# A change to a kernel

A Trainium2 kernel in raw Bass. Each change is traced through the code before it is run; then its result is given, and at the end why.

## The inputs

From the reference program:

~~~python
D_MODEL = 1024
BATCH = 1
SEQ = 256
DEPTH = 1
CHUNK = 64
N_META = 16
N_HEADS = 8
HEAD_DIM = 64
V_HEAD_DIM = 2 * HEAD_DIM
ATT_QK = N_HEADS * 2 * HEAD_DIM
ATT_V = N_HEADS * V_HEAD_DIM
CONV_CH = D_MODEL
CONV_K = 31
D_FF = 2816
FFN_CONV_K = 3
QB = 128
NEG_INF = -1e30
IN_COLS = 2 * ATT_QK + ATT_V + 2 * CONV_CH + 2 * D_MODEL
N_MEM = 256
EPS = 1e-6
NEG = -1e30
A_HEADS = 16
A_HEAD_DIM = 64
A_WIDTH = A_HEADS * A_HEAD_DIM
MOBA_BLOCK = 256
MOBA_TOPK = 3
MOBA_Q_CHUNK = 32
ROPE_THETA = 10000.0
B_HEADS = 8
B_KEY_DIM = 128
B_VAL_DIM = D_MODEL // B_HEADS
B_KEY_WIDTH = B_HEADS * B_KEY_DIM
B_VAL_WIDTH = B_HEADS * B_VAL_DIM
HGRN_CHUNK = 64
X_HEADS = 4
X_HEAD_DIM = D_MODEL // X_HEADS
FFN_HIDDEN = ((8 * D_MODEL + 3 * 256 - 1) // (3 * 256)) * 256
IN_WIDTHS = (A_WIDTH, A_WIDTH, A_WIDTH, B_KEY_WIDTH, B_KEY_WIDTH, B_VAL_WIDTH, B_VAL_WIDTH, D_MODEL, D_MODEL)
IN_WIDTH = A_WIDTH * 3 + B_KEY_WIDTH * 2 + B_VAL_WIDTH * 2 + D_MODEL * 2
def setup_inputs(seed=0):
    out = dict(first_inputs(seed))
    for name, value in second_inputs(seed + 1).items():
        if name != "x":
            out[name + "_2"] = value
    return out
def setup_inputs(seed=0):
    import zlib
    import numpy as np
    out = dict(_drawn_inputs(seed))
    spreads = {}
    factors = {'lambda_k1': 3.355,
     'lambda_q2': 3.542,
     'conv_dw_b': 3.691,
     'conv_ln_b': 6.857,
     'ffn_dw_b': 3.499,
     'norm_mix_g_2': 5.071,
     'hgrn_lb_logits_2': 3.103,
     'hgrn_norm_g_2': 8.0,
     'norm_x_g_2': 8.0,
     'norm_mem_g_2': 8.0,
     'norm_ffn_g_2': 16.42,
     'final_norm_g_2': 7.768}
    for name, (base, spread) in spreads.items():
        noise = np.random.default_rng([zlib.crc32(name.encode()), seed]).standard_normal(out[name].shape)
        drawn = base * np.exp(spread * noise) if base else spread * noise
        out[name] = __import__('jax').numpy.asarray(drawn.astype(out[name].dtype))
    for name, factor in factors.items():
        out[name] = (out[name] * factor).astype(out[name].dtype)
    return out
~~~

## The kernel

This version passes the check below. Parts that the changes do not touch are left out, as marked.

~~~python
from contextlib import ExitStack
import concourse.bass as bass
from concourse import mybir
F32 = mybir.dt.float32
F32R = mybir.dt.float32r
I32 = mybir.dt.int32
ALU = mybir.AluOpType
ACT = mybir.ActivationFunctionType
AX = mybir.AxisListType.X
P = 128
D = 1024
KB = D // P
# ... lines 13 to 17 left out
TQ = T1 - Q0
HEADS = 8
# ... lines 20 to 35 left out
TABLE = [
# ... lines 37 to 40 left out
    ("inv_freq", 1), ("eps6", 1), ("eps5", 1), ("causal", P), ("level_masks", len(LEVELS) * P),
# ... lines 42 to 48 left out
PHASES = [
    ("heads1", 4, (0, 1, 2, 3, 0, 1, 2, 3), (2,) * 8),
    ("mem_v", 1, (0, 1, 2, 3), (2,) * 4),
# ... lines 52 to 69 left out
SPLIT = ("heads1", "mem_v", "up1", "up1_end", "down1", "down1_end", "forget", "heads2", "mix_out2", "cross_q", "up2", "up2_end", "down2", "down2_end")
# ... lines 71 to 74 left out
BANKS = {"heads1": (0, 1, 2) * 5 + (1,), "mem_v": (0, 1, 2, 0, 1, 2, 0, 1), "heads2": (0, 1) * 8}
CONV_BANK = 3
# ... lines 77 to 111 left out
    def before(self, phase, i, t):
        _, _, _, used, _, _, _, banks = self.at[phase]
        b = banks[t]
        return i * banks.count(b) + (1 + used[b] + banks[:t].count(b))
STREAM = Stream()
CREDITED = ("tile_read", "bank_full", "bank_read", "probs_ready", "level_ready", "decay_ready", "conv_ready", "act_ready")
# ... lines 118 to 126 left out
BODY[('vector', 'heads1')] = {'bank_full4': 4, 'dve_step': 79, 'bank_read4': 4, 'bank_full6': 4, 'conv_ready': 2}
# ... lines 128 to 134 left out
class Tally:
    def __init__(self, engine):
        self.engine, self.base, self.inside, self.i, self.body = engine, {}, {}, None, {}
    def before(self, sem, k=1):
        v = self.now(sem)
        (self.base if self.i is None else self.inside)[sem.name] = \
            (self.base if self.i is None else self.inside).get(sem.name, 0 if self.i is not None else credit(sem.name)) + k
        return v
    def next(self, sem, k=1):
        self.before(sem, k)
        return self.now(sem)
    def now(self, sem, but=0):
        v = self.base.get(sem.name, credit(sem.name)) - but
        if self.i is not None:
# ... lines 149 to 163 left out
def blocks_kernel(nc, a):
    ctx = ExitStack()
    with ctx:
# ... lines 167 to 178 left out
        xT = sb("xT", [P, KB, T1])
        sq = sb("sq", [P, KB, T1])
        k_mem = sb("k_mem", [P, KB, SEQ])
        v_mem = sb("v_mem", [P, 2, D])
        glu = sb("glu", [P, KB, TAPS - 1 + T1])
        conv = sb("conv", [P, KB, TQ])
        branch = sb("branch", [P, 3 * KB, TQ])
# ... lines 186 to 188 left out
        root = sb("root", [P, T1])
# ... lines 190 to 192 left out
        x_high = rounded("x_high", [P, KB, T1], "xT")
        x_low = rounded("x_low", [P, KB, TQ], "glu")
        act_high = rounded("act_high", [P, FT, SEQ], "act")
        act_low = rounded("act_low", [P, FT, TQ], "branch")
# ... lines 197 to 200 left out
        ps = ctx.enter_context(nc.psum_tensor("ps", [P, 8, 512], F32))
# ... lines 202 to 215 left out
        qT = carve(work, 0, 2, TQ)
# ... lines 217 to 225 left out
        qM = carve(work, 4598, HEADS, LEAD)
        kM = carve(work, 4614, HEADS, META)
        sM = carve(work, 0, 2 * HEADS, META)
        aM = carve(work, 256, HEADS, META)
        aMT = carve(work, 384, HEADS, LEAD)
# ... lines 231 to 234 left out
        att_root = carve(actf, 2048, 2, 4 * TQ)
        vM = carve(actf, 4608, D)
        bT = conv_f = conv[:, :, :].rearrange("p a b -> p (a b)")
        bT = carve(conv_f, 0, HEADS, SEQ)
        gluf = glu[:, :, :].rearrange("p a b -> p (a b)")
        kh = carve(gluf, 0, HEADS, SEQ)
        attf = branch[:, :, :].rearrange("p a b -> p (a b)")[:, 2 * KB * TQ:3 * KB * TQ]
# ... lines 242 to 245 left out
        sqf = sq[:, :, :].rearrange("p a b -> p (a b)")
# ... lines 247 to 284 left out
        bank_full = {b: sem(f"bank_full{b}") for b in range(2, 8)}
        bank_read = {b: sem(f"bank_read{b}") for b in range(2, 8)}
        dve_step, act_step, pool_step = sem("dve_step"), sem("act_step"), sem("pool_step")
        consts_ready = sem("consts_ready")
        squared, rooted, normed = sem("squared"), sem("rooted"), sem("normed")
        max_ready, probs_ready = sem("max_ready"), sem("probs_ready")
        kv_ready = sem("kv_ready")
        conv_ready = sem("conv_ready")
        meta_shift, meta_exp, meta_probs, meta_T, meta_done = (sem(n) for n in ("meta_shift", "meta_exp", "meta_probs", "meta_T", "meta_done"))
        att_gated = sem("att_gated")
        centered, conv_root, conv_scaled, conv_act = (sem(n) for n in ("centered", "conv_root", "conv_scaled", "conv_act"))
# ... lines 296 to 319 left out
        def _(sp):
            for k in range(0, KB, 2):
                sp.dma_start(res[:, k:k + 2, :], a["h_in"][:, k:k + 2, :]).then_inc(res_in, 16)
            for s in [*tile_read, *bank_full.values(), *bank_read.values(), probs_ready, level_ready, decay_ready, conv_ready, *act_ready]:
                sp.sem_inc(s, 1)
            last = [[] for _ in range(RING)]
            def load(phase, i, c, free):
                first, _, _, _, _, slots, _, _ = STREAM.at[phase]
                for sem_, value in free:
                    sp.wait_ge(sem_, value)
                sp.dma_start(ring[:, slots[c], :], a["weights"][i * len(slots) + (first + c)]).then_inc(landed[slots[c]], 16)
# ... lines 331 to 356 left out
            sp.dma_start(a["out"], xT[:, :, 0:SEQ]).then_inc(out_sent, 16)
            sp.wait_ge(out_sent, 16)
        @block.tensor
        def _(pe):
            n = Tally("tensor")
            def tile(phase, i, t, moving, width, ready=None):
# ... lines 363 to 367 left out
                for k in range(KB):
                    if ready is not None and t == 0:
                        pe.wait_ge(ready[0], ready[1] + k)
# ... lines 371 to 373 left out
            def by_token(phase, i, t, first, src, extra=None):
# ... lines 375 to 379 left out
                if extra:
                    for k in range(KB):
                        pe.matmul(ps[0:extra, b, CW:2 * CW], src(k, 0, extra), ring[:, slot, k * CW:(k + 1) * CW],
                                  start=k == 0, stop=k == KB - 1)
                for k in range(KB):
                    mm = pe.matmul(ps[:, b, 0:CW], src(k, first, P), ring[:, slot, k * CW:(k + 1) * CW],
                                   start=k == 0, stop=k == KB - 1)
                mm.then_inc(tile_done, 1)
            def channel_sum(bank, src, width, ready, order=tuple(range(KB))):
                hold(pe, bank_read[bank], n.now(bank_read[bank]))
                for k in order:
                    pe.wait_ge(ready, n.next(ready))
                    mm = pe.matmul(ps[:, bank, 0:width], ones, src[:, k, 0:width], start=k == order[0], stop=k == order[-1])
                mm.then_inc(bank_full[bank], 1)
            def norm_sum(width, src=sq):
                hold(pe, rooted, n.before(rooted))
                channel_sum(4, src, width, squared)
# ... lines 397 to 433 left out
            def split_chunk(phase, i, c, width, first=None, x_low=x_low):
                high, low = weight_parts(phase, c)
                banks = [STREAM.bank(phase, 2 * c + e) for e in range(2)]
                def products(es, w, x, begin=False, end=False, ready=None):
                    for k in range(KB):
                        if ready:
                            pe.wait_ge(ready, first + k + 1)
# ... lines 441 to 445 left out
                if first is not None:
# ... lines 447 to 449 left out
                    products((0, 1), high, x_high, begin=True, ready=x_high_ready)
                    wait_low(phase, i, c)
                    products((0, 1), low, x_high)
                    products((0, 1), high, x_low, end=True, ready=x_low_ready)
# ... lines 454 to 484 left out
            with pe.Fori(0, 4) as i:
                n.enter("heads1", i)
                def proj(t):
                    if t in (0, 1, 10, 11, 12, 13):
                        split_tile("heads1", i, t, x_high, x_low1, TQ, Q0)
                    elif t in (4, 5):
                        split_by_token("heads1", i, t, META + P * (t % 2), x_high, x_low1, extra=t == 5)
                    elif t < 10:
                        split_tile("heads1", i, t, x_high, x_low1, T1)
                    else:
                        pe.wait_ge(x_low_ready, 2 * KB)
                        split_tile("heads1", i, t, mem_high, mem_low, SEQ)
                for t in range(6):
                    proj(t)
                pe.wait_ge(kv_ready, n.next(kv_ready))
                scores1(0)
                for u in range(3):
                    proj(6 + 2 * u)
                    proj(7 + 2 * u)
                    if u >= 1:
                        values1(u - 1)
                    turn1(u)
                    scores1(u + 1)
                proj(12)
                proj(13)
                values1(2)
                turn1(3)
                proj(14)
                values1(3)
                proj(15)
                n.leave(4)
            for j in range(2 * HEADS):
                m, h = j // HEADS, j % HEADS
                if j == 0:
                    hold(pe, bank_read[4], n.now(bank_read[4]))
                mm = pe.matmul(ps[0:LEAD, 4 + m, h * META:(h + 1) * META], qM[HD * m:HD * m + HD, h, :],
                               kM[HD * m:HD * m + HD, h, :], start=True, stop=True)
            mm.then_inc(bank_full[4], 1)
            def mem_v(t):
                split_by_token("mem_v", 0, t, P * (t % 2), mem_high, mem_low)
            mem_v(0)
            mem_v(1)
            mem_v(2)
            mem_v(3)
            pe.wait_ge(meta_probs, 1)
            hold(pe, bank_read[6], n.now(bank_read[6]))
            for h in range(HEADS):
                mm = pe.transpose(ps[0:META, 6, LEAD * h:LEAD * h + LEAD], aM[0:LEAD, h, :], ident[0:LEAD, 0:LEAD])
            mm.then_inc(bank_full[6], 1)
            mem_v(4)
            pe.wait_ge(meta_T, 1)
            hold(pe, bank_read[7], n.before(bank_read[7]))
            for h in range(HEADS):
# ... lines 538 to 556 stand in the diff
                tile("mix_out1", 0, t, lambda k: xT[:, k, 0:TQ], TQ, ready=(mixed, 1))
            norm_sum(TQ)
            def ffn(up, down, width, count):
                split_chunk(up, 0, 0, width, first=INPUTS["ffn" + up[-1]] * KB)
                for c in range(1, 4):
                    split_chunk(up, 0, c, width)
                with pe.Fori(1, 5) as i:
                    for c in range(4):
                        split_chunk(up, i, c, width)
                for c in range(2):
                    split_chunk(up + "_end", 0, c, width)
                def chunk(phase, i, c, first, last):
                    high, low = weight_parts(phase, c)
                    kb = i * 8 + 2 * c if phase == down else 16 + 2 * c
                    pe.wait_ge(hidden_low, (count - 1) * FT + kb + 2)
                    pe.wait_ge(split_high, STREAM.split(phase, i, c) * 2)
                    for step_, (w, x) in enumerate(((high, act_high), (high, act_low), (low, act_high))):
                        if step_ == 2:
                            wait_low(phase, i, c)
                        for kk in range(2):
                            for t in range(KB):
                                mm = pe.matmul(ps[:, DOWN_BANK + t // 2, t % 2 * SEQ:(t % 2 + 1) * SEQ],
                                               w[:, kk * D + t * P:kk * D + t * P + P], x[:, kb + kk, 0:SEQ],
                                               start=first and step_ == 0 and kk == 0 and t % 2 == 0,
                                               stop=last and step_ == 2 and kk == 1, skip_group_check=True)
                                if last and step_ == 2 and kk == 1 and t % 2 == 1:
                                    mm.then_inc(tile_done, 1)
                    if not last:
                        mm.then_inc(tile_done, 1)
                for c in range(4):
                    chunk(down, 0, c, c == 0, False)
                for c in range(4):
                    chunk(down, 1, c, False, False)
                for c in range(3):
                    chunk(down + "_end", 0, c, False, c == 2)
                norm_sum(SEQ)
            ffn("up1", "down1", TQ, 1)
            norm_sum(SEQ)
            split_chunk("forget", 0, 0, SEQ, first=INPUTS["mix2"] * KB, x_low=x_low2)
            for c in range(1, 4):
                split_chunk("forget", 0, c, SEQ, x_low=x_low2)
            def rotate(i, src, t):
                hold(pe, bank_read[2], n.before(bank_read[2]))
                for b in range(2):
                    pe.wait_ge(tile_read[b], STREAM.before("heads2", i, t + b) + 1)
                pe.matmul(ps[:, 2, :], col("rotate", 0, P), src[:, :, :].rearrange("p a b -> p (a b)"),
                          start=True, stop=True).then_inc(bank_full[2], 1)
            def scores2(j):
# ... lines 605 to 710 left out
            for t in range(4):
                tile("branch_a", 0, t, lambda k: ya[:, k, :], SEQ, ready=(bank_read[6], ya_first + 1))
            head_sums(lambda j: sq[:, j, 0:SEQ], SEQ, squared)
            for t in range(4, 8):
                tile("branch_a", 0, t, lambda k: ya[:, k, :], SEQ)
                if t == 5:
                    head_sums(lambda j: sq[:, 4 + j, 0:SEQ], SEQ, squared)
            for t in range(8):
                tile("branch_b", 0, t, lambda k: oh[:, k, :], SEQ, ready=(hgrn_ready, 1))
            split_chunk("mix_out2", 0, 0, SEQ, first=INPUTS["mixed2"] * KB)
# ... lines 721 to 750 left out
            for h in range(4):
                split_chunk("cross_q", 0, h, SEQ, first=INPUTS["cross"] * KB if h == 0 else None)
# ... lines 753 to 768 left out
        def _(sc):
            n = Tally("scalar")
            def act_fn(out, src, fn, sem_, **kw):
                ins = sc.activation(out, src, fn, **kw)
                ins.then_inc(sem_, 1)
                n.before(sem_)
                return ins
            def copy_tile(phase, i, t, out, src, scale=1.0, fn=ACT.Copy):
                b = STREAM.bank(phase, t)
                sc.wait_ge(tile_done, STREAM.done(phase, i, t))
                sc.activation(out, src, fn, scale=scale).then_inc(tile_read[b], 1)
            def root_of_mean(bank, width, count, eps, out, sem_):
                sc.wait_ge(bank_full[bank], n.next(bank_full[bank]))
                sc.activation(out, ps[:, bank, 0:width], ACT.Sqrt, bias=col(eps), scale=1.0 / count).then_inc(sem_, 1)
            def high_parts(phase, i, c, free):
                slot, p = STREAM.at[phase][5][c % len(STREAM.at[phase][5])], STREAM.parity(phase, c)
                sc.wait_ge(landed[slot], STREAM.landed(phase, i, c))
                if free is not None:
# ... lines 787 to 790 left out
            def x_high_parts(dst, src, width, first):
                for k in range(KB):
                    sc.wait_ge(normed, first + k + 1)
                    sc.activation(dst[:, k, 0:width], src[:, k, 0:width], ACT.Copy).then_inc(x_high_ready, 1)
# ... lines 795 to 798 left out
            for k in range(KB):
                act_fn(sq[:, k, :], res[:, k, :], ACT.Square, squared)
            root_of_mean(4, T1, D, "eps6", root[:, :], rooted)
            sc.wait_ge(mem_in, 16)
            for k in range(KB):
                act_fn(k_mem[:, k, :], mem[:, k, :], ACT.Square, squared)
            x_high_parts(x_high, sq, T1, NORMS["mix1"] * KB)
            high_parts("heads1", 0, 0, None)
            high_parts("heads1", 0, 1, None)
            root_of_mean(4, SEQ, D, "eps6", root[:, 0:SEQ], rooted)
# ... lines 809 to 829 left out
            with sc.Fori(0, 4) as i:
# ... lines 831 to 838 left out
                for t in (0, 1):
                    copy_tile("heads1", i, t, qT[:, t, :], ps[:, STREAM.bank("heads1", t), 0:TQ], HD ** -0.5)
# ... lines 841 to 858 left out
                tanh1(6, tanh_b[:, 0, :])
                tanh1(7, tanh_b[:, 1, :])
                ahead1(3)
                turned1(0)
                exps1(1)
                ahead1(4)
                output1(i, 0)
                turned1(1)
                exps1(2)
                tanh1(10, gates[:, i * 2, :])
                tanh1(11, gates[:, i * 2 + 1, :])
                ahead1(5)
                output1(i, 1)
                turned1(2)
                exps1(3)
                tanh1(12, gates[:, i * 2 + KB, :])
                tanh1(13, gates[:, i * 2 + KB + 1, :])
                ahead1(6)
                output1(i, 2)
                turned1(3)
                copy_tile("heads1", i, 14, k_mem[:, i * 2, :], ps[:, STREAM.bank("heads1", 14), 0:SEQ])
                output1(i, 3)
                copy_tile("heads1", i, 15, k_mem[:, i * 2 + 1, :], ps[:, STREAM.bank("heads1", 15), 0:SEQ])
                ahead1(7)
                n.leave(4)
            sc.dma_start(pos_i, a["positions"]).then_inc(pos_in, 16)
            sc.wait_ge(meta_shift, 2)
            sc.activation(sM[0:LEAD, :, :], sM[0:LEAD, :, :], ACT.Exp).then_inc(meta_exp, 1)
            def mem_v(t):
                copy_tile("mem_v", 0, t, v_mem[:, t % 2, t // 2 * CW:(t // 2 + 1) * CW],
                          ps[:, STREAM.bank("mem_v", t), 0:CW])
                if t in (1, 3):
                    high_parts("mem_v", 0, t // 2 + 2, STREAM.done("mem_v", 0, t))
            mem_v(0)
            mem_v(1)
            mem_v(2)
            mem_v(3)
            sc.wait_ge(bank_full[6], n.next(bank_full[6]))
            sc.activation(aMT[0:META, :, :], ps[0:META, 6, 0:LEAD * HEADS].rearrange("p (h q) -> p h q", q=LEAD),
                          ACT.Copy).then_inc(meta_T, 1)
            mem_v(4)
            sc.wait_ge(bank_full[7], n.next(bank_full[7]))
            sc.activation(att[:, :, 0:LEAD], ps[:, 7, 0:LEAD * HEADS].rearrange("p (h q) -> p h q", q=LEAD),
                          ACT.Copy).then_inc(bank_read[7], 1)
            sc.wait_ge(bank_read[7], 1 + 4 * 4 + 1)
            for h in range(HEADS):
                act_fn(sq[:, h, 0:TQ], att[:, h, :], ACT.Square, squared)
# ... lines 906 to 923 stand in the diff
            def down_high(down, between=None):
                free = [STREAM.done(down, d // 4, d % 4) for d in range(8)] + [STREAM.done(down + "_end", 0, 0)]
                for d in range(9):
                    if d + 2 < 8:
                        high_parts(down, (d + 2) // 4, (d + 2) % 4, free[d])
                    else:
                        high_parts(down + "_end", 0, d + 2 - 8, free[d])
                    if between and d == 2:
                        between()
            def squares_of_sum(phase, src, then=None):
                for t in range(KB + 1):
                    for name, c, at, _ in splits_between(phase, then):
                        if t == at:
                            high_parts(name, 0, c, STREAM.done(phase, 0, t - 1))
                    if t < KB:
                        b = STREAM.bank(phase, t)
                        sc.wait_ge(tile_read[b], STREAM.before(phase, 0, t) + 1)
                        act_fn(sq[:, t, 0:src(t).shape[-1]], src(t), ACT.Square, squared)
            squares_of_sum("mix_out1", lambda t: res[:, t, Q0:T1], "up1")
            root_of_mean(4, TQ, D, "eps6", root[:, 0:TQ], rooted)
            x_high_parts(x_high, sq, TQ, NORMS["ffn1"] * KB)
            def ahead(phase, i, c, up):
                free = STREAM.done(phase, i, 2 * c + 1)
                if phase == up:
                    high_parts(up, i, c + 2, free)
                else:
                    high_parts("down" + up[-1], 0, c, free)
            def ffn_taps(up, weights):
                def group(phase, i, j, g):
                    hold(sc, act_ready[g % 2], n.before(act_ready[g % 2], 2))
                    for e in range(4):
                        t = 4 * (g % 2) * (phase == up) + e
                        w = j + e if e < 2 else j + (FT + e - 2)
                        bk = STREAM.bank(phase, t)
                        sc.wait_ge(tile_done, STREAM.done(phase, i, t))
                        act_fn(taps[:, 4 * (g % 2) + e, :], ps[:, bk, 0:SEQ], ACT.Identity, tap0,
                               scale=table[:, bass.ds(w * 3 + AT["ffn_dw_w"], 1)] if not isinstance(w, int) else col("ffn_dw_w", 3 * w),
                               bias=table[:, bass.ds(w + AT["ffn_dw_b"], 1)] if not isinstance(w, int) else col("ffn_dw_b", w))
                        if e == 1:
                            for x in range(2):
                                tx = 4 * (g % 2) * (phase == up) + x
                                sc.wait_ge(tile_read[STREAM.bank(phase, tx)], STREAM.before(phase, i, tx) + 1)
                                act_fn(silu_g[:, 2 * (g % 2) + x, :], taps[:, 4 * (g % 2) + x, :], ACT.Silu, gate_act)
                        if e % 2 == 1:
                            ahead(phase, i, t // 2, up)
                return group
            group = ffn_taps("up1", None)
# ... lines 971 to 976 left out
            def squares_after_down(down, src):
                for t in range(KB):
                    sc.wait_ge(tile_read[t // 2], STREAM.before(down + "_end", 0, t // 2) + 1)
                    act_fn(sq[:, t, 0:SEQ], src(t), ACT.Square, squared)
# ... lines 981 to 989 left out
            root_of_mean(4, SEQ, D, "eps6", root[:, 0:SEQ], rooted)
            for k in range(KB):
                sc.wait_ge(normed, NORMS["final1"] * KB + k + 1)
                act_fn(sq[:, k, 0:SEQ], res2[:, k, :], ACT.Square, squared)
            root_of_mean(4, SEQ, D, "eps6", root[:, 0:SEQ], rooted)
            x_high_parts(x_high, sq, SEQ, NORMS["mix2"] * KB)
# ... lines 996 to 1034 left out
            sc.wait_ge(cum_ready, HEADS)
            with sc.Fori(0, 4) as i:
# ... lines 1037 to 1051 left out
                copy2(2, iN[:, 0, :])
                copy2(3, iN[:, 1, :])
                ahead2(1)
                head_keys(i, 0)
                head_keys(i, 1)
                decay(2)
                decay(3)
                hold(sc, bank_full[4], n.before(bank_full[4], 4))
                copy2(4, q_r[:, 0, :], scale=HD ** -0.5)
                copy2(5, q_r[:, 1, :], scale=HD ** -0.5)
                ahead2(2)
                decay(4)
                decay(5)
                copy2(6, k_r[:, 0, :])
                copy2(7, k_r[:, 1, :])
                ahead2(3)
                decay(6)
                cross_decay(i, 0)
                hold(sc, bank_full[6], n.now(bank_full[6]))
                copy2(8, vA[:, 0, :])
                copy2(9, vA[:, 1, :])
                exps2(0)
                ahead2(4)
                decay(7)
                decay(8)
                hgrn_output(i, 0)
                copy2(10, gates[:, i * 2, 0:SEQ], fn=ACT.Tanh, scale=0.5)
                turned2()
                exps2(1)
                for x in range(9, 13):
                    decay(x)
                copy2(11, gates[:, i * 2 + 1, 0:SEQ], fn=ACT.Tanh, scale=0.5)
                turned2()
                exps2(2)
                ahead2(5)
                decay(13)
                cross_decay(i, 1)
                copy2(12, gates[:, i * 2 + KB, 0:SEQ], fn=ACT.Tanh, scale=0.5)
                output2(i, 0)
                turned2()
                exps2(3)
                copy2(13, gates[:, i * 2 + KB + 1, 0:SEQ], fn=ACT.Tanh, scale=0.5)
                turned2()
                ahead2(6)
                tanh2(14, tanh_o[:, 0, :], tanh_ready)
                hgrn_output(i, 1)
                output2(i, 1)
# ... lines 1099 to 1105 stand in the diff
                for j in range(4):
                    root_of_mean(4 + j, SEQ, P, "eps6", head_root[:, g, j * SEQ:(j + 1) * SEQ], bank_read[4 + j])
            for sem_ in split_low:
                sc.wait_ge(sem_, STREAM.split("heads2", 3, 9))
            for t in range(KB):
                if t in (4, 6):
                    high_parts("mix_out2", 0, t // 2 - 2, STREAM.done("branch_b", 0, t - 1))
                sc.wait_ge(mixed, KB + t + 1)
                sc.activation(x_high[:, t, 0:SEQ], sq[:, t, 0:SEQ], ACT.Copy).then_inc(x_high_ready, 1)
            squares_of_sum("mix_out2", lambda t: res2[:, t, :], "cross_q")
            root_of_mean(4, SEQ, D, "eps6", root[:, 0:SEQ], rooted)
            x_high_parts(x_high, sq, SEQ, NORMS["cross"] * KB)
            def exps_x(h):
                sc.wait_ge(max_ready, n.next(max_ready))
                for blk in range(2):
                    ins = sc.activation(pX[:, blk, :], ps[:, 4, blk * SEQ:(blk + 1) * SEQ], ACT.Exp,
                                        bias=nmax[:, blk:blk + 1], accum_out=rsum[:, blk:blk + 1])
                ins.then_inc(bank_read[4], 1)
            def turned_x(h):
                sc.wait_ge(bank_full[5], n.next(bank_full[5]))
                hold(sc, bank_full[6], n.now(bank_full[6]))
                sc.activation(pXT.rearrange("p a b -> p (a b)"), ps[:, 5, :], ACT.Copy).then_inc(bank_read[5], 1)
            def output_x(h):
                sc.wait_ge(bank_full[6], n.next(bank_full[6]))
                sc.activation(oX[:, 2 * h:2 * h + 2, :], ps[:, 6, :].rearrange("p (e t) -> p e t", t=SEQ), ACT.Copy)\
                  .then_inc(bank_read[6], 1)
            def query_x(h):
                for t in (2 * h, 2 * h + 1):
                    copy_tile("cross_q", 0, t, qX[:, t, :], ps[:, STREAM.bank("cross_q", t), 0:SEQ], SEQ ** -0.5)
                if h < 2:
                    high_parts("cross_q", 0, h + 2, STREAM.done("cross_q", 0, 2 * h + 1))
            query_x(0)
            query_x(1)
            exps_x(0)
            query_x(2)
            turned_x(0)
            exps_x(1)
            output_x(0)
            query_x(3)
            turned_x(1)
            exps_x(2)
            output_x(1)
            turned_x(2)
            exps_x(3)
            output_x(2)
            turned_x(3)
            output_x(3)
            n.next(bank_full[4], 4)
            squares_of_sum("cross_out", lambda t: res2[:, t, :], "up2")
            root_of_mean(4, SEQ, D, "eps6", root[:, 0:SEQ], rooted)
            x_high_parts(x_high, sq, SEQ, NORMS["ffn2"] * KB)
# ... lines 1157 to 1172 left out
            root_of_mean(4, SEQ, D, "eps6", root[:, 0:SEQ], rooted)
        @block.vector
        def _(ve):
# ... lines 1176 to 1179 left out
            def norm(width, src, dst, weight, roots):
                ve.wait_ge(rooted, roots)
                step(ve.reciprocal(rinv[:, 0:width], root[:, 0:width]))
                for k in range(KB):
                    ve.scalar_tensor_tensor(dst(k), src(k), col(weight, k), rinv[:, 0:width], ALU.mult, ALU.mult)\
                      .then_inc(normed, 1)
            def x_low_parts(dst, src, high, width, name):
                for k in range(KB):
                    ve.wait_ge(x_high_ready, INPUTS[name] * KB + k + 1)
                    ve.tensor_tensor(dst[:, k, 0:width], src[:, k, 0:width], high[:, k, 0:width].bitcast(F32), ALU.subtract)\
# ... lines 1190 to 1192 left out
            norm(T1, lambda k: res[:, k, :], lambda k: sq[:, k, :], "norm_mix_w", 1)
            x_low_parts(x_low1, sq, x_high, T1, "mix1")
# ... lines 1195 to 1206 left out
            step(ve.tensor_scalar(neg_lam, neg_lam, -LAMBDA_INIT, None, ALU.add))
# ... lines 1208 to 1212 left out
            def combine1(u):
# ... lines 1214 to 1219 left out
                ve.scalar_tensor_tensor(a1[:, 0:width], ps[:, 5, 0:width], coef[:, 0:1], a1[:, 0:width],
                                        ALU.mult, ALU.add).then_inc(probs_ready, 1)
            def glu1(i, h):
# ... lines 1223 to 1225 left out
                ve.scalar_tensor_tensor(glu[:, i * 2 + h, TAPS - 1:TAPS - 1 + T1], tanh_b[:, h, :], 1.0,
                                        ps[:, b, 0:T1], ALU.add, ALU.mult).then_inc(tile_read[b], 1)
            def pair(j):
                return slice(j, j + 2) if isinstance(j, int) else bass.ds(j, 2)
            def conv_lead(j):
# ... lines 1231 to 1236 left out
                step(ve.tensor_tensor(conv[:, pair(j), 0:LEAD], lead_s, spread(bias, LEAD), ALU.add))
            def conv_taps(j, first, end):
                for k in range(first, end):
                    for h in range(2):
                        w = col("conv_dw_w", (j + h) * TAPS + k)
                        u = glu[:, j + h, META + k:META + k + SEQ]
                        acc = ps[:, CONV_BANK, h * SEQ:(h + 1) * SEQ]
                        if k == 0:
                            hold(ve, conv_ready, n.now(conv_ready))
                            ve.tensor_scalar(acc, u, w, col("conv_dw_b", j + h), ALU.mult, ALU.add)\
                              .then_inc(dve_step, 1)
                            n.before(dve_step)
                        elif k < TAPS - 1:
                            ve.wait_ge(dve_step, n.now(dve_step, 1))
                            ve.scalar_tensor_tensor(acc, u, w, acc, ALU.mult, ALU.add).then_inc(dve_step, 1)
                            n.before(dve_step)
                        else:
                            ve.wait_ge(dve_step, n.now(dve_step, 1 - h))
                            ve.scalar_tensor_tensor(conv[:, j + h, LEAD:TQ], u, w, acc, ALU.mult, ALU.add)\
                              .then_inc(conv_ready, 1)
                if end == TAPS:
                    n.before(conv_ready, 2)
            def pair1(i, earlier):
                if earlier is not None:
                    conv_taps(earlier, 13, 25)
                maxima1(0)
                if earlier is not None:
                    conv_taps(earlier, 25, 27)
                combine1(0)
                if earlier is not None:
                    conv_taps(earlier, 27, 29)
                maxima1(1)
                if earlier is not None:
                    conv_taps(earlier, 29, TAPS)
                combine1(1)
                glu1(i, 0)
                glu1(i, 1)
                maxima1(2)
                ve.wait_ge(tile_read[STREAM.bank("heads1", 9)], STREAM.before("heads1", i, 9) + 1)
                conv_lead(i * 2)
                combine1(2)
                conv_taps(i * 2, 0, 4)
                maxima1(3)
                conv_taps(i * 2, 4, 6)
                combine1(3)
                conv_taps(i * 2, 6, 13)
            n.next(bank_full[4], 2)
            pair1(0, None)
            with ve.Fori(0, 3) as i:
                n.enter("heads1", i)
                pair1(i + 1, i * 2)
                n.leave(3)
            ve.wait_ge(bank_full[4], n.next(bank_full[4]))
            for m in range(2):
                s_m = ps[0:LEAD, 4 + m, 0:HEADS * META].rearrange("p (h k) -> p h k", k=META)
                top = m_max[:, m * HEADS:(m + 1) * HEADS]
                step(ve.tensor_reduce(top, s_m, AX, ALU.max))
                ve.tensor_tensor(sM[0:LEAD, m * HEADS:(m + 1) * HEADS, :], s_m, spread(top, META), ALU.subtract)\
                  .then_inc(meta_shift, 1)
            conv_taps(6, 13, 18)
            ve.wait_ge(meta_exp, 1)
            step(ve.reduce_sum(m_sum, sM[0:LEAD, :, :], AX))
            step(ve.reciprocal(m_sum, m_sum))
            step(ve.tensor_tensor(sM[0:LEAD, :, :], sM[0:LEAD, :, :], spread(m_sum, META), ALU.mult))
# ... lines 1301 to 1309 stand in the diff
                r_g = att_root[:, g, :]
                step(ve.reciprocal(r_g, r_g))
# ... lines 1312 to 1326 stand in the diff
                  .then_inc(tile_read[b], 1)
                ve.wait_ge(tile_read[b], STREAM.before("conv_out", 0, t) + 1)
                ve.tensor_tensor(xT[:, t, 0:TQ], xT[:, t, 0:TQ], att[:, t, :], ALU.add).then_inc(mixed, 1)
            def add_tiles(phase, dst, width, then=None):
                for t in range(KB + 1):
                    for name, c, _, at in splits_between(phase, then):
                        if t == at:
                            low_half(ve, name, 0, c, 0)
                    if t < KB:
                        b = STREAM.bank(phase, t)
                        ve.wait_ge(tile_done, STREAM.done(phase, 0, t))
                        ve.scalar_tensor_tensor(dst(t), ps[:, b, 0:width], HALF[phase], dst(t), ALU.mult, ALU.add)\
                          .then_inc(tile_read[b], 1)
            HALF = {"mix_out1": 0.5, "mix_out2": 0.5, "cross_out": 1.0}
            def low_v(phase, i, c):
                low_half(ve, phase, i, c, 0)
            def down_low(down, between=None):
                for d in range(2, 8):
                    low_v(down, d // 4, d % 4)
                    if between and d == 3:
                        between()
                for d in range(3):
                    low_v(down + "_end", 0, d)
            add_tiles("mix_out1", lambda t: res[:, t, Q0:T1], TQ, "up1")
            norm(TQ, lambda k: res[:, k, Q0:T1], lambda k: sq[:, k, 0:TQ], "norm_ffn_w", 3)
            x_low_parts(x_low, sq, x_high, TQ, "ffn1")
            def behind(phase, i, c, up):
                if phase == up:
                    low_v(up, i, c + 2)
                else:
                    low_v("down" + up[-1], 0, c)
            def group1(phase, i, j, g):
                for e in range(4):
                    t = 4 * (g % 2) * (phase == "up1") + e
                    w = j + e if e < 2 else j + (FT + e - 2)
                    b = STREAM.bank(phase, t)
                    acc = taps[:, 4 * (g % 2) + e, :]
                    def tap(k):
                        return table[:, bass.ds(w * 3 + (AT["ffn_dw_w"] + k), 1)] if not isinstance(w, int) else \
                            col("ffn_dw_w", 3 * w + k)
                    ve.wait_ge(tap0, n.next(tap0))
                    step(ve.scalar_tensor_tensor(acc, ps[:, b, 1:SEQ + 1], tap(1), acc, ALU.mult, ALU.add))
                    ve.scalar_tensor_tensor(acc, ps[:, b, 2:SEQ + 2], tap(2), acc, ALU.mult, ALU.add)\
                      .then_inc(tile_read[b], 1)
                    if e >= 2:
                        ve.wait_ge(tile_read[b], STREAM.before(phase, i, t) + 1)
                        ve.wait_ge(gate_act, n.next(gate_act))
                        ve.tensor_tensor(branch[:, j + (e - 2), 0:SEQ], silu_g[:, 2 * (g % 2) + e - 2, :], acc, ALU.mult)\
# ... lines 1375 to 1383 left out
            def add_down(down, dst):
                for b in range(4):
                    ve.wait_ge(tile_done, STREAM.done(down + "_end", 0, 2 + b))
                    ve.tensor_tensor(dst(b), ps[:, DOWN_BANK + b, :].rearrange("p (t s) -> p t s", s=SEQ), dst(b), ALU.add)\
                      .then_inc(tile_read[b], 1)
            def tables1():
# ... lines 1390 to 1393 left out
                step(ve.tensor_scalar(turns, ang, 0.15915494309189535, MAGIC, ALU.mult, ALU.add))
                step(ve.tensor_scalar(turns, turns, -MAGIC, None, ALU.add))
                for part in TWO_PI:
                    step(ve.scalar_tensor_tensor(ang, turns, -part, ang, ALU.mult, ALU.add))
                ve.tensor_scalar(sin, ang, -PI_IN, PI_IN, ALU.max, ALU.min).then_inc(angle_ready, 1)
                step(ve.tensor_scalar(ang, ang, 1.5707963267948966, None, ALU.add))
                step(ve.tensor_scalar(over, ang, 3.141592653589793, -6.283185307179586, ALU.is_gt, ALU.mult))
                step(ve.tensor_tensor(ang, ang, over, ALU.add))
# ... lines 1402 to 1407 left out
                step(ve.tensor_tensor(lb_t[:, 16:24], lb_t[:, 0:8], lb_t[:, 8:16], ALU.add))
                step(ve.reciprocal(lb_t[:, 16:24], lb_t[:, 16:24]))
                step(ve.tensor_tensor(lb, lb_t[:, 0:8], lb_t[:, 16:24], ALU.mult))
                step(ve.tensor_scalar(one_lb, lb, -1.0, 1.0, ALU.mult, ALU.add))
# ... lines 1412 to 1416 left out
            norm(SEQ, lambda k: res2[:, k, :], lambda k: sq[:, k, 0:SEQ], "norm_mix_g_2", 5)
            ve.wait_ge(split_low[1], STREAM.split("down1_end", 0, 0))
            x_low_parts(x_low2, sq, x_high, SEQ, "mix2")
            low_v("forget", 0, 1)
            for t in range(KB):
                b = STREAM.bank("forget", t)
                ve.wait_ge(tile_read[b], STREAM.before("forget", 0, t) + 1)
                step(ve.tensor_scalar(bT[:, t, :], bT[:, t, :], one_lb[:, t:t + 1], lb[:, t:t + 1], ALU.mult, ALU.add))
                step(ve.tensor_scalar(kh[:, t, :], bT[:, t, :], -KEY_SCALE, KEY_SCALE, ALU.mult, ALU.add))
# ... lines 1426 to 1429 left out
            with ve.Fori(0, HEADS) as i:
                n.enter("cumulate", i)
                for half in range(2):
                    part = bT[:, i, half * P:half * P + P]
                    ins = ve.tensor_tensor_scan(part, ones, part, 0.0, ALU.mult, ALU.add)
                ins.then_inc(cum_ready, 1)
                n.leave(HEADS)
# ... lines 1437 to 1476 left out
            def rope2(x, bank):
# ... lines 1478 to 1481 left out
                ve.tensor_tensor(x, x, rope_t, ALU.add).then_inc(bank_read[bank], 1)
            def maxima2(j):
                ve.wait_ge(bank_full[4], n.next(bank_full[4]))
                blocks = ps[:, 4, 0:4 * P].rearrange("p (a b) -> p a b", b=P)[:, 0:3:2, :]
                step(ve.tensor_tensor(blocks, blocks, col("causal", 0, P).rearrange("p (o b) -> p o b", o=1).to_broadcast([P, 2, P]),
                                      ALU.add))
# ... lines 1488 to 1494 left out
            def silu2(i, t, x, tanh, out):
                b = STREAM.bank("heads2", t)
                ve.wait_ge(tanh_ready, n.next(tanh_ready))
                ve.scalar_tensor_tensor(out, tanh, 1.0, ps[:, b, 0:SEQ], ALU.add, ALU.mult).then_inc(tile_read[b], 1)
# ... lines 1499 to 1550 left out
            def gate_a(ts):
                for t in ts:
                    b = STREAM.bank("branch_a", t)
                    ve.wait_ge(tile_done, STREAM.done("branch_a", 0, t))
                    ve.scalar_tensor_tensor(xT[:, t, 0:SEQ], gates[:, t, 0:SEQ], 1.0, ps[:, b, 0:SEQ], ALU.add, ALU.mult)\
# ... lines 1556 to 1567 left out
            def low_mixed(t):
                ve.wait_ge(x_high_ready, INPUTS["mixed2"] * KB + t + 1)
                ve.tensor_tensor(x_low[:, t, 0:SEQ], sq[:, t, 0:SEQ], x_high[:, t, 0:SEQ].bitcast(F32), ALU.subtract)\
                  .then_inc(x_low_ready, 1)
            for t in range(KB):
                b = STREAM.bank("branch_b", t)
                ve.wait_ge(tile_done, STREAM.done("branch_b", 0, t))
                ve.scalar_tensor_tensor(branch_t[:, t % 2, :], gates[:, KB + t, 0:SEQ], 1.0, ps[:, b, 0:SEQ], ALU.add, ALU.mult)\
                  .then_inc(tile_read[b], 1)
                ve.wait_ge(tile_read[b], STREAM.before("branch_b", 0, t) + 1)
                ve.tensor_tensor(sq[:, t, 0:SEQ], xT[:, t, 0:SEQ], branch_t[:, t % 2, :], ALU.add).then_inc(mixed, 1)
# ... lines 1579 to 1584 left out
            norm(SEQ, lambda k: res2[:, k, :], lambda k: sq[:, k, 0:SEQ], "norm_x_g_2", 6)
            x_low_parts(x_low, sq, x_high, SEQ, "cross")
# ... lines 1587 to 1599 left out
            norm(SEQ, lambda k: res2[:, k, :], lambda k: sq[:, k, 0:SEQ], "norm_ffn_g_2", 7)
            x_low_parts(x_low, sq, x_high, SEQ, "ffn2")
# ... lines 1602 to 1619 left out
            norm(SEQ, lambda k: res2[:, k, :], lambda k: xT[:, k, 0:SEQ], "final_norm_g_2", 8)
        @block.gpsimd
        def _(gp):
# ... lines 1623 to 1664 left out
            for c in range(4):
                both("mem_v", 0, c)
# ... lines 1667 to 1671 left out
            gp.wait_ge(cum_ready, HEADS)
# ... lines 1673 to 1701 left out
def kernel(**inputs):
# ... lines 1703 to 1706 left out
    every = list(range(0, D, CW))
    w1, w2 = x["w_in"][0], x["w_in_2"][0]
    stream = []
    for i in range(4):
        stream += chunks_of(w1, [s * D + i * CW for s in (0, 1, 2, 4, 3, 5, 6)])
        stream += chunks_of(x["wkv_x_2"][0], [i * CW])
    stream += chunks_of(x["wkv_x_2"][0], [D + c for c in every])
    stream += chunks_of(x["w_conv_out"][0], every) + chunks_of(x["w_out"][0], every)
    def ffn(up, down):
        for j in range(0, FF, CW):
            stream.extend(chunks_of(up, [j, FF + j]))
        v = down.reshape(FT // 2, 2, P, D)
        stream.extend(v[c].transpose(1, 0, 2).reshape(P, -1) for c in range(FT // 2))
    ffn(x["w_up"][0], x["w_down"][0])
    stream += chunks_of(w2, [4 * D + c for c in every])
    for i in range(4):
        stream += chunks_of(w2, [s * D + i * CW for s in (3, 5, 0, 1, 2, 7, 8, 6)])
# ... lines 1724 to 1746 left out
    put("eps5", 1e-5)
# ... lines 1748 to 1771 left out
    return y.transpose(1, 0, 2).reshape(D, SEQ).T[None]
~~~

## The check

Each version is built for the chip and then run in the instruction-level simulator with its race detector on. The run must end, and the outputs must be finite and agree with the reference within bounds. A version can fail by a data race, a semaphore race, a deadlock, NaN or inf, wrong values, a read of memory that it has not written, or a refusal by the build. The simulator fills memory that was never written with NaN and refuses most reads of bytes that still belong to an earlier tile.

## Change 1, to the kernel above

~~~diff
--- before.py
+++ after.py
@@ -538,19 +538,21 @@
                 mm = pe.matmul(ps[:, 7, LEAD * h:LEAD * h + LEAD], vM[0:META, h * P:h * P + P], aMT[0:META, h, :],
                                start=True, stop=True)
             mm.then_inc(bank_full[7], 1)
-            mem_v(5)
-            def head_sums(src, width, ready):
+            def head_sums(src, width, ready, first=None):
                 for b in range(4, 8):
                     hold(pe, bank_read[b], n.before(bank_read[b]))
-                    pe.wait_ge(ready, n.next(ready))
+                    pe.wait_ge(ready, n.next(ready) if first is None else first + b - 3)
                     pe.matmul(ps[:, b, 0:width], ones, src(b - 4), start=True, stop=True).then_inc(bank_full[b], 1)
-            head_sums(lambda j: sq[:, j, 0:TQ], TQ, squared)
+            pe.wait_ge(conv_ready, 1 + KB)
+            channel_sum(CONV_BANK, conv, TQ, conv_ready)
+            mem_v(5)
+            att_first = n.before(squared, HEADS)
+            head_sums(lambda j: sq[:, j, 0:TQ], TQ, squared, att_first)
+            channel_sum(CONV_BANK, xT, TQ, squared)
+            n.before(bank_read[CONV_BANK])
             mem_v(6)
-            head_sums(lambda j: sq[:, 4 + j, 0:TQ], TQ, squared)
-            channel_sum(4, conv, TQ, conv_ready)
+            head_sums(lambda j: sq[:, 4 + j, 0:TQ], TQ, squared, att_first + 4)
             mem_v(7)
-            channel_sum(5, sq, TQ, squared)
-            n.before(bank_read[5])
             for t in range(8):
                 tile("conv_out", 0, t, lambda k: conv[:, k, :], TQ, ready=(conv_act, 1))
             for t in range(8):
@@ -906,18 +908,19 @@
                 if h == 3:
                     mem_v(5)
             n.next(bank_full[4])
+            n.next(bank_full[CONV_BANK])
+            for k in range(KB):
+                sc.wait_ge(centered, k + 1)
+                act_fn(xT[:, k, 0:TQ], conv[:, k, :], ACT.Square, squared)
             for j in range(4):
                 root_of_mean(4 + j, TQ, P, "eps6", att_root[:, 0, j * TQ:(j + 1) * TQ], bank_read[4 + j])
+            root_of_mean(CONV_BANK, TQ, D, "eps5", root[:, 0:TQ], bank_read[CONV_BANK])
             mem_v(6)
             for j in range(4):
                 root_of_mean(4 + j, TQ, P, "eps6", att_root[:, 1, j * TQ:(j + 1) * TQ], bank_read[4 + j])
-            mem_v(7)
             for k in range(KB):
-                sc.wait_ge(centered, k + 1)
-                act_fn(sq[:, k, 0:TQ], conv[:, k, :], ACT.Square, squared)
-            n.next(bank_full[4])
-            root_of_mean(5, TQ, D, "eps5", root[:, 0:TQ], bank_read[5])
-            for k in range(KB):
+                if k == 4:
+                    mem_v(7)
                 sc.wait_ge(conv_scaled, k + 1)
                 sc.activation(conv[:, k, :], conv[:, k, :], ACT.Silu, scale=col("conv_ln_w", k),
                               bias=col("conv_ln_b", k)).then_inc(conv_act, 1)
@@ -1099,7 +1102,7 @@
                 tanh2(15, tanh_o[:, 1, :], tanh_ready)
                 ahead2(7)
                 n.leave(4)
-            sc.wait_ge(bank_read[3], 1 + 2 * HEADS)
+            sc.wait_ge(bank_read[3], 1 + 1 + 2 * HEADS)
             for h in range(HEADS):
                 act_fn(sq[:, h, 0:SEQ], oh[:, h, :], ACT.Square, squared)
             for g in range(2):
@@ -1301,9 +1304,10 @@
             ve.scalar_tensor_tensor(aM[0:LEAD, :, :], sM[0:LEAD, HEADS:, :], neg_lam[0:LEAD, :], sM[0:LEAD, 0:HEADS, :],
                                     ALU.mult, ALU.add).then_inc(meta_probs, 1)
             conv_taps(6, 18, TAPS)
-            ve.wait_ge(bank_full[4], n.next(bank_full[4], 3))
+            n.next(bank_full[4], 2)
+            ve.wait_ge(bank_full[CONV_BANK], n.next(bank_full[CONV_BANK]))
             for k in range(KB):
-                ve.scalar_tensor_tensor(conv[:, k, :], ps[:, 4, 0:TQ], -1.0 / D, conv[:, k, :], ALU.mult, ALU.add)\
+                ve.scalar_tensor_tensor(conv[:, k, :], ps[:, CONV_BANK, 0:TQ], -1.0 / D, conv[:, k, :], ALU.mult, ALU.add)\
                   .then_inc(centered, 1)
             def gate_heads(g):
                 heads = att[:, 4 * g:4 * g + 4, :].rearrange("p h t -> p (h t)")
@@ -1312,15 +1316,18 @@
                 step(ve.scalar_tensor_tensor(heads, heads, sub_w, r_g, ALU.mult, ALU.mult))
                 ve.scalar_tensor_tensor(heads, gates[:, 4 * g:4 * g + 4, :].rearrange("p h t -> p (h t)"), 1.0, heads,
                                         ALU.add, ALU.mult).then_inc(att_gated, 1)
-            ve.wait_ge(bank_read[7], 1 + 4 * 4 + 1 + 2)
-            gate_heads(0)
-            ve.wait_ge(bank_read[5], 1 + 2 + 1)
+            n.next(bank_full[CONV_BANK])
+            ve.wait_ge(bank_read[CONV_BANK], n.next(bank_read[CONV_BANK]))
             step(ve.reciprocal(rinv[:, 0:TQ], root[:, 0:TQ]))
             for k in range(KB):
                 ve.tensor_tensor(conv[:, k, :], conv[:, k, :], rinv[:, 0:TQ], ALU.mult).then_inc(conv_scaled, 1)
-            gate_heads(1)
-            ve.wait_ge(att_gated, 2)
+            ve.wait_ge(bank_read[7], 1 + 4 * 4 + 1 + 1)
+            gate_heads(0)
             for t in range(KB):
+                if t == 3:
+                    ve.wait_ge(bank_read[7], 1 + 4 * 4 + 1 + 2)
+                    gate_heads(1)
+                ve.wait_ge(att_gated, t // 4 + 1)
                 b = STREAM.bank("conv_out", t)
                 ve.wait_ge(tile_done, STREAM.done("conv_out", 0, t))
                 ve.scalar_tensor_tensor(xT[:, t, 0:TQ], gates[:, KB + t, :], 1.0, ps[:, b, 0:TQ], ALU.add, ALU.mult)\
~~~

### Trace

**Step 1. The hunks.**
- Tensor hunk: `head_sums` gains `first`. The conv sum moves from bank 4 to `CONV_BANK` (3), ahead of `mem_v(5)`. The sum of squares moves from bank 5 with source `sq` to bank 3 with source `xT`, ahead of `mem_v(6)`. Semaphores touched: `conv_ready`, `squared`, `bank_full[3]`, `bank_read[3]`.
- Scalar hunk: squares of `conv` go to `xT`, before the head roots. The conv root reads bank 3 and raises `bank_read[3]`. `mem_v(7)` moves into the Silu loop.
- Scalar heads2 hunk: the `bank_read[3]` constant becomes `1 + 1 + 2 * HEADS`.
- Vector hunk 1: centering waits on `bank_full[3]` and reads bank 3.
- Vector hunk 2: scaling precedes `gate_heads(0)`; `gate_heads(1)` moves into the conv_out loop at t = 3.

**Step 2. Counts on `squared`.** Let S be the tensor value before the block. `att_first = n.before(squared, HEADS)` gives S and advances the tally to S+8. The first `head_sums` waits `first + b - 3`: S+1 to S+4 for b = 4..7. The second, with `att_first + 4`, waits S+5 to S+8. `channel_sum(CONV_BANK, xT, ...)` waits S+9 to S+16. The scalar engine issues eight squares of `att` and then eight of `conv` into `xT`, so each number names the right producer.

**Step 3. First use of bank 3 by TensorE.** Can the conv sum overwrite tap accumulators still in use? `conv_taps` ends with increments of `conv_ready`, 2 per pair over 4 pairs, plus a credit of 1, making 9. `pe.wait_ge(conv_ready, 1 + KB)` waits for 9. The last op of each channel, which reads `acc`, carries the increment, so every accumulator has been read. The per-k waits of 2 to 9 are then already met. The bank is free at that point.

**Step 4. Tallies of `bank_full` and `bank_read`.** Bank 3 is filled twice. The scalar side takes `n.next(bank_full[CONV_BANK])` and then `root_of_mean`, two in all; the vector side takes two `n.next` calls. `bank_full[4]` drops from four to three here on scalar (meta and two roots); on vector it is one plus `n.next(bank_full[4], 2)`, also three. `bank_read[3]` rises once, from the scalar root; tensor has `n.before(bank_read[CONV_BANK])`, vector waits for 2, and the later constant becomes 18. These agree. The bodies of `hold` and `credit` and some heads2 users are left out.

**Step 5. `xT` as scratch.** `x_high` is laid over `xT`. Could a heads1 matmul still read it when scalar writes `xT[:, 0, 0:TQ]`? That write waits `centered` ≥ 1, which follows `bank_full[3]` from a matmul issued after the heads1 loop. The Trainium skill's TensorE page says matmuls complete in program order, so those reads are over. Later, vector writes `xT` in the conv_out loop only after `bank_read[3]` ≥ 2, hence after the sum of `xT` has finished. Both sides close. Aliases of `mem_high` and `mem_low` stand in left-out lines.

**Step 6. Second use of bank 3 by TensorE.** Who still reads the conv sum when the sum of squares starts? The reader is vector:
`ve.scalar_tensor_tensor(conv[:, k, :], ps[:, CONV_BANK, 0:TQ], -1.0 / D, ...)`, eight instructions, each raising `centered`.
The writer is TensorE: `pe.matmul(ps[:, bank, 0:width], ones, src[:, k, 0:width], start=k == order[0], ...)` with bank 3. Its guards are `hold(pe, bank_read[bank], n.now(bank_read[bank]))` and `pe.wait_ge(ready, n.next(ready))`.

The hold first. No `bank_read[3]` increment comes between the two sums, and the tensor tally advances only afterwards, with `n.before(bank_read[CONV_BANK])`. The value asked is 1, the initial credit, so centering is not covered.

The per-k wait by hand:
- k = 0: TensorE waits `squared` ≥ S+9. Scalar produces that after `sc.wait_ge(centered, 1)`. Vector has finished only centering k = 0; k = 1 to 7 still have to read bank 3.
- k = 3: TensorE waits S+12, which needs `centered` ≥ 4. Centering 4 to 7 remains unordered.
- k = 7: S+16 needs `centered` ≥ 8. Only here is vector known to be finished.

The k = 0 matmul has start set and overwrites columns 0 to TQ of bank 3, the same columns that centering 1 to 7 reads.

**Step 7. Could another edge cover it?** Between the two sums TensorE issues `mem_v(5)` and one `head_sums`. `mem_v(5)` uses bank 2, drained by scalar `copy_tile`; its weight halves come from scalar `high_parts` and gpsimd `both("mem_v", 0, c)`. `head_sums` waits on `squared` S+1 to S+4 and `bank_read[4..7]`, raised on scalar for the att copies and earlier work, `bank_read[5]` so far only by its initial credit. None waits for `centered` = 8. Scalar, before its first `xT` square, waits only for `centered` ≥ 1. The tensor queue can also be well past `mem_v(5)` by then. No printed line orders centering 1 to 7 before the k = 0 matmul.

The passing version put the two sums in banks 4 and 5, so the per-k handshake was harmless there. Sharing one bank removes that separation. The skill's PSUM page also makes a TensorE write beside a VectorE read of one bank and quadrant a collision, even without equal bytes.

**Step 8. The remaining places.** Scaling writes `conv` in place after `bank_read[3]` ≥ 2, hence after all scalar squares read it. `gate_heads(0)` waits `bank_read[7]` = 19: credit 1, 16 from heads1, 1 att copy, 1 root. ACT is strict FIFO, and this root comes after every square of `att`. `gate_heads(1)` waits 20. The t = 3 trip needs `att_gated` 1, while t = 4 needs 2, both already issued. Scalar's `mem_v(7)` at k = 4 needs TensorE's `mem_v(7)`, which precedes conv_out; that needs the second `head_sums`, which needs the group 0 roots, issued earlier. No cycle appears.

**Step 9. Weighing.** Counts, aliases shown and progress hold. The one fault is the reuse of bank 3: seven vector reads of the conv sum are unordered with the starting matmul of the sum of squares. Wrong centering values could follow, but the race detector should meet the unordered accesses first. The forecast is a data race on PSUM bank 3.

Verdict before the run: it fails with a data race (chance of passing: 4 in 100).

### Result

The version failed with a data race.

~~~text
PsumBankConflict: PSUM bank conflict (core 0): PE WRITE(ps) and the earlier DVE READ(ps) both use PSUM bank 3, partitions 0-31, and nothing orders them: the earlier instruction is DVE instruction #427 and engine PE is only synchronized with DVE instructions through #420.
Prior Instruction I-8936 : DVE TensorScalarPtr out=[dt.float32@conv_set+1806:[[2064, 128], [1, 258]]] in=[dt.float32@ps_set+1536:[[4096, 128], [1, 258]], -0.0009765625, dt.float32@conv_set+1806:[[2064, 128], [1, 258]]] op0=AluOpType.mult reverse0=False op1=AluOpType.add reverse1=False apply_transpose=False is_tensor_scalar_addr=False is_scalar_tensor_tensor=True is_tensor_tensor_scan=False negate_second_output=False  update:S[centered]++1
Current Instruction I-1490 :  PE Matmult wait:S[squared]>=25 out=[dt.float32@ps_set+1536:[[4096, 128], [1, 258]]] in=[dt.float32@xT_set:[[2176, 128], [1, 258]], dt.float32@table_sb_set+793:[[2204, 128], [1, 128]]] start_tensor_calc=True stop_tensor_calc=False tile_size=(128, 128) tile_position=(0, 0) 
~~~

## Trying a fix

Step 6 found it: DVE #427, reading `conv_set+1806` = 7 * 258, is centering k = 7; PE's `squared` >= 25 is S+9 with S = 16, ordering DVE only through #420, centering k = 0. The repair must supply `centered` >= KB before the starting matmul.

~~~diff
--- before.py
+++ after.py
@@ -549,4 +549,5 @@
             att_first = n.before(squared, HEADS)
             head_sums(lambda j: sq[:, j, 0:TQ], TQ, squared, att_first)
+            pe.wait_ge(centered, KB)
             channel_sum(CONV_BANK, xT, TQ, squared)
             n.before(bank_read[CONV_BANK])
~~~

The wait for `centered` at 8 puts all eight vector reads of bank 3 before the overwriting matmul. Centering needs only the first `bank_full[3]`, already issued, so no cycle arises, and no tally moves. The remaining risk is a fault the race hid: left-out aliases of `xT`, or left-out counts on `bank_full[5]` and `bank_read[3]` in heads2. The printed counts agree, so a pass is likely. Chance of passing: 84 in 100.

The patched version passed the check.

The run confirms that the counts still agree and nothing deadlocks in the simulator; the patched version was not run on a chip. The patch cures the fault with no more order than needed, since every centering reads the columns that the first matmul overwrites. It gives up the overlap of the sum's first matmuls with the remaining centerings. The run tests the change's hunks together, so none is proven alone.

## Why change 1 failed

The deciding rule is from the Trainium skill's PSUM page: two engines on one bank and quadrant must be kept apart by a semaphore. Banks 4 and 5 protected these lines before the change. A chip is exposed too: overlap raises `PSUM_COLLISION`, and a later centering could read overwritten sums (not run).

The trace in hindsight. Steps 6 and 7 decided it, and both hold on the point at issue: the k = 0 wait proves one centering only, and no other edge covers the rest.

The hold value of 1 in step 6 rests on the left-out bodies of `hold` and `credit`. Step 7's account of who raises `bank_read[4..7]` rests partly on left-out scalar lines. The aliases of `mem_high` and `mem_low` in step 5 were left open. Step 1's list of semaphores is incomplete: the hunks also take one count each from `bank_full[4]`, `bank_full[5]` and `bank_read[5]`, and step 4 follows only the first of these. The race does not turn on them. The pass of the patched version supports the counts in steps 2 and 4 and the absence of a cycle in step 8, within the simulator.

To carry over. When two reductions that had separate PSUM banks are moved into one, check that the second's starting matmul waits for the last reader of the first; a per-slice handshake that proves only the first read no longer suffices.
